# A change to a kernel

A Trainium2 kernel in raw Bass. Each change is traced through the code before it is run; then its result is given, and at the end why.

## The inputs

From the reference program:

~~~python
D_MODEL = 2048
BATCH = 1
SEQ = 256
DEPTH = 1
MIX_WIDTH = D_MODEL
ATTN_WIDTH = MIX_WIDTH // 2
LRU_WIDTH = MIX_WIDTH - ATTN_WIDTH
HEAD_DIM = 64
N_Q_HEADS = ATTN_WIDTH // HEAD_DIM
N_KV_HEADS = 4
Q_PER_KV = N_Q_HEADS // N_KV_HEADS
WINDOW = 128
BLOCK = 128
ROPE_THETA = 10000.0
LRU_BLOCK = 64
N_LRU_BLOCKS = LRU_WIDTH // LRU_BLOCK
CONV_WIDTH = 4
CONV_PAD_LEFT = 2
CONV_PAD_RIGHT = CONV_WIDTH - 1 - CONV_PAD_LEFT
LRU_C = 8.0
PEER_HEADS = 8
PEER_QDIM = 256
PEER_HALF = PEER_QDIM // 2
N_KEYS = 128
N_EXPERTS = N_KEYS * N_KEYS
PEER_TOPK = 16
PEER_CHUNK = 128
EPS = 1e-6
NEG = -1e30
Q_COLS = N_Q_HEADS * HEAD_DIM
KV_COLS = N_KV_HEADS * HEAD_DIM
IN_COLS = Q_COLS + 2 * KV_COLS + 2 * LRU_WIDTH
DEPTH_2 = 2
N_A_LAYERS = DEPTH_2 // 2
N_B_LAYERS = DEPTH_2 - N_A_LAYERS
SSD_EXPAND = 2
SSD_D_INNER = SSD_EXPAND * D_MODEL
SSD_HEAD_DIM = 64
SSD_N_HEADS = SSD_D_INNER // SSD_HEAD_DIM
SSD_N_GROUPS = 8
SSD_HEADS_PER_GROUP = SSD_N_HEADS // SSD_N_GROUPS
def setup_inputs(seed=0):
    out = dict(first_inputs(seed))
    for name, value in second_inputs(seed + 1).items():
        if name != "x":
            out[name + "_2"] = value
    return out
def setup_inputs(seed=0):
    import zlib
    import numpy as np
    out = dict(_drawn_inputs(seed))
    spreads = {}
    factors = {'sink': 8.0,
     'fwd_ba': 8.0,
     'fwd_bx': 8.0,
     'bwd_ba': 8.0,
     'bwd_bx': 8.0,
     'g_attn_out': 4.927,
     'g_lru_out': 5.356,
     'g_ffn': 8.0,
     'ada_b_2': 6.647,
     'ln_g_2': 3.938,
     'ln_b_2': 4.016,
     'a_conv_b_2': 8.0,
     'a_D_2': 8.0,
     'a_norm_g_2': 8.0}
    for name, (base, spread) in spreads.items():
        noise = np.random.default_rng([zlib.crc32(name.encode()), seed]).standard_normal(out[name].shape)
        drawn = base * np.exp(spread * noise) if base else spread * noise
        out[name] = __import__('jax').numpy.asarray(drawn.astype(out[name].dtype))
    for name, factor in factors.items():
        out[name] = (out[name] * factor).astype(out[name].dtype)
    return out
~~~

## The kernel

This version passes the check below. Parts that the changes do not touch are left out, as marked.

~~~python
from contextlib import ExitStack
import numpy as np
import concourse.bass as bass
from concourse import mybir
ALU = mybir.AluOpType
ACT = mybir.ActivationFunctionType
AX = mybir.AxisListType
F32 = mybir.dt.float32
F32R = mybir.dt.float32r
BF16 = mybir.dt.bfloat16
U32 = mybir.dt.uint32
ds = bass.ds
P = 128
S = 256
# ... lines 15 to 31 left out
ADA = 512
DI = 4096
SG, SN, SHEADS = 8, 128, 64
XC = DI // P
BC = XC + 2 * SG
# ... lines 37 to 64 left out
STREAM = [
# ... lines 66 to 68 left out
    ("xbc", 24), ("z", 16), ("a_out", 16), ("k2", 12), ("v2", 12), ("z2", 4), ("q2", 12), ("b_out", 4),
# ... lines 70 to 76 left out
ADA_STAGES = [("up1", 2), ("down0", 3), ("up2", 2), ("down1", 3), ("up3", 2), ("down3", 3),
              ("z", 3), ("a_out", 3), ("kv2", 3)]
ADA_SEGMENT = {"down0": 2, "down1": 4, "down3": 6, "z": 7, "a_out": 1, "kv2": 3}
# ... lines 80 to 88 left out
class Chain:
    def __init__(self, eng, sem):
        self.eng, self.sem, self.n = eng, sem, 0
# ... lines 92 to 98 left out
    def wait(self, back=0):
        n = self.n - back
        self.eng.wait_ge(self.sem, n if self.offset is None else self.offset + n)
# ... lines 102 to 104 left out
    def loop_from(self, j, first, per):
        self.start, self.per = self.n, per
        self.offset = j * per - first * per
# ... lines 108 to 111 left out
def build(nc, a, out):
    ctx = ExitStack()
    with ctx:
        def psum(name, shape, dt=F32):
            return ctx.enter_context(nc.psum_tensor(name, shape, dt))
        def sb(name, shape, dt=F32, group=None):
            return (group or ctx).enter_context(nc.sbuf_tensor(name, shape, dt))
        names = {}
        def sem(name):
            if name not in names:
                names[name] = ctx.enter_context(nc.semaphore(name))
            return names[name]
        PS = psum("PS", [P, 8, 512])
# ... lines 125 to 150 left out
        stat = sb("stat", [P, 16])
# ... lines 152 to 214 left out
        acc_up = sb("acc_up", [P, 2, ADA], F32, experts)
        acc_down = sb("acc_down", [P, 3, ADA], F32, experts)
        st2_hi = sb("st2_hi", [P, 2, S], F32R, experts)
        st2_lo = sb("st2_lo", [P, 2, S], F32R, experts)
        gate_sum = sb("gate_sum", [P, 2, EB, 8], F32, experts)
        experts.close()
        final = ExitStack()
        row = sb("row", [P, D], F32, final)
        final.close()
        peer.close()
        ssd = ExitStack()
        for_a = ExitStack()
        a_lo = sb("a_lo", [P, XC, S], F32R, for_a)
        a_gate = sb("a_gate", [P, D], F32, for_a)
        a_product = sb("a_product", [P, TT, TILE], F32, for_a)
        for_a.close()
        for_a = ExitStack()
        a_space = sb("a_space", [P, XC, S], F32, for_a)
        a_rows = sb("a_rows", [P, 2, D], F32, for_a)
        for_a.close()
        xbc = sb("xbc", [P, BC, S], F32, ssd)
        spreading = ExitStack()
        gate_space = sb("gate_space", [P, 2, D], F32, spreading)
        ada_a = sb("ada_a", [P, 3, ADA], F32, spreading)
        ada_acc_a = sb("ada_acc_a", [P, 3, ADA], F32, spreading)
        a_bn = sb("a_bn", [P, TT, 4, 6], F32, spreading)
        a_moments = sb("a_moments", [P, TT, 2], F32, spreading)
# ... lines 242 to 248 stand in the diff
        causal = sb("causal", [P, 384], F32, ssd)
        dts = sb("dts", [SHEADS, 2, S], F32, ssd)
        zt = sb("zt", [P, 2, S], F32, ssd)
        dtn = sb("dtn", [P, TT, SHEADS], F32, ssd)
        acn = sb("acn", [P, TT, SHEADS], F32, ssd)
        for_dt = ExitStack()
        w_dt = sb("w_dt", [P, KC, SHEADS], F32, for_dt)
        for_dt.close()
        sq = sb("sq", [P, 4, S], F32, ssd)
        for_dt = ExitStack()
        w_dt_hi = sb("w_dt_hi", [P, KC, SHEADS], F32R, for_dt)
        w_dt_lo = sb("w_dt_lo", [P, KC, SHEADS], F32R, for_dt)
        for_dt.close()
        cbm = sb("cbm", [P, 2, 384], F32, ssd)
        ex = sb("ex", [P, 4, 384], F32, ssd)
        ada_z = sb("ada_z", [P, 3, ADA], F32, ssd)
        ada_acc_z = sb("ada_acc_z", [P, 3, ADA], F32, ssd)
        rg = sb("rg", [P, SG * S], F32, ssd)
        decay_rows = sb("decay_rows", [P, 4, S], F32, ssd)
        decay_kept = nc.dram_tensor("decay_kept", (SHEADS, S), F32).ap()
        ssd.close()
        dil = ExitStack()
        k2T = sb("k2T", [P, DG * DH, S], F32, dil)
        v2n = sb("v2n", [P, TT, DG * DH * P], F32, dil)
        xt2_hi = sb("xt2_hi", [P, KC, S], F32R, dil)
        xt2_lo = sb("xt2_lo", [P, KC, S], F32R, dil)
        cd = sb("cd", [P, CD.n], F32, dil)
# ... lines 276 to 302 left out
        CHUNKS = {"down0": 0, "down1": 64, "down2": 128, "down3": 192, "a_out": 256}
# ... lines 304 to 315 left out
        def st(first, second, s):
            return (first if s < 2 else second)[:, s % 2, :]
# ... lines 318 to 342 left out
        def _(sp):
# ... lines 344 to 347 left out
            def weight(name, j, u, half=0):
                first = name == STREAM[0][0] and type(j) is int
                if not first:
                    sp.wait_ge(lo_done, 4 * (j + FIRST_BODY[name]) + u - 3)
                sp.dma_start(raw[:, u, :], tile_source(name, j, u, half)).then_inc(raw_loaded[u], 16)
            for name, n in STREAM:
                if name[:-1] == "down":
                    for half in range(2):
                        with sp.Fori(8 * half, 8 * half + 8) as j:
# ... lines 357 to 359 left out
                if name == "xbc":
                    with sp.Fori(0, 10) as j:
# ... lines 362 to 364 left out
                    sp.dma_start(decay_kept, dts[:, 1, :]).then_inc(sem("decay_stored"), 16)
                    with sp.Fori(10, n) as j:
# ... lines 367 to 374 left out
                with sp.Fori(start, n) as j:
# ... lines 376 to 384 left out
        def _(pool):
# ... lines 386 to 398 left out
            def lows(name, start=0, end=None):
                if start == 0:
                    pool.wait_ge(lo_done, 4 * (FIRST_BODY[name] + 1))
                with pool.Fori(start, end or NB[name]) as j:
# ... lines 403 to 415 left out
            def ada_tiles(stage, k, buffer):
                for q in range(3):
                    ada_tile(stage, ADA_SEGMENT[stage], k, q, q, buffer)
            for quarter in range(1, QUARTERS):
                with pool.Fori(0, 16) as k:
                    for slot, segment in enumerate((0, 5)):
                        ada_tile(f"up{quarter}", segment, k, quarter - 1, slot, ada)
                down = f"down{quarter - 1 if quarter < 3 else 3}"
                with pool.Fori(0, 16) as k:
                    ada_tiles(down, k, ada)
            pool.wait_ge(sem("peer_added"), 2 * QUARTERS)
            pool.dma_start(row[:, :], a["rows"][0].partition_broadcast(P)).then_inc(sem("rows_loaded"), 16)
            pool.dma_start(w_dt[:, :, :], a["w_dt"]).then_inc(sem("w_dt_loaded"), 16)
            pool.dma_start(causal[:, :], a["causal"]).then_inc(sem("w_dt_loaded"), 16)
            lows("xbc", 0, 14)
            pool.wait_ge(sem("decay_stored"), 16)
            for n in range(4):
                load_row(n)
            lows("xbc", 14)
            pool.wait_ge(sem("mod_done"), 6)
            ada_tiles("z", 0, ada_z)
            for n in range(4, SHEADS + 6):
                if n < SHEADS:
                    pool.wait_ge(sem("decays_read"), n - 3)
                    load_row(n)
                if n >= 6 and (n - 6) % 4 < 3 and (n - 6) // 4 < 15:
                    q = (n - 6) % 4
                    ada_tile("z", ADA_SEGMENT["z"], (n - 6) // 4 + 1, q, q, ada_z)
            pool.wait_ge(sem("sums_out"), SG)
# ... lines 445 to 453 stand in the diff
                pool.dma_start(a_rows[:, r, :], a["rows"][1 + r].partition_broadcast(P)).then_inc(sem("rows_loaded"), 16)
            pool.dma_start(cd[:, :], a["cd"]).then_inc(sem("distances_loaded"), 16)
            with pool.Fori(0, 16) as k:
                ada_tiles("kv2", k, ada_k)
            pool.wait_ge(tile_used, 4 * FIRST_BODY["b_out"])
            pool.dma_start(gate_row[:, :], gates_kept[1].partition_broadcast(P)).then_inc(sem("gate_loaded"), 16)
            pool.wait_ge(sem("head_product"), DH)
            for r in range(2):
                pool.dma_start(last_rows[:, r, :], a["rows"][3 + r].partition_broadcast(P))\
                    .then_inc(sem("rows_loaded"), 16)
        @block.tensor
        def _(pe):
            def three(o, w_h, w_l, x_h, x_l, start, stop):
                pe.matmul(o, w_h, x_h, start=start, stop=False, skip_group_check=True)
                pe.matmul(o, w_h, x_l, start=False, stop=False, skip_group_check=True)
                return pe.matmul(o, w_l, x_h, start=False, stop=stop, skip_group_check=True)
            def block_product(name, j, b, o, source=(xt_hi, xt_lo)):
                for h in range(2):
                    u = 2 * b + h
                    pe.wait_ge(lo_done, 4 * j + (4 * FIRST_BODY[name] + u + 1))
                    for k in range(8):
                        w = slice(k * P, k * P + P)
                        last = three(o, w_hi[:, u, w], w_lo[:, u, w],
                                     source[0][:, 8 * h + k, :], source[1][:, 8 * h + k, :],
                                     h == 0 and k == 0, h == 1 and k == 7)
                    last.then_inc(tile_used, 1)
            def channel_blocks(name, free, before):
                with pe.Fori(0, NB[name]) as j:
# ... lines 482 to 484 left out
            def turned_blocks(name, free, before, n, between=()):
# ... lines 486 to 497 left out
                for end, work in between:
                    if end > start:
                        with pe.Fori(start, end) as j:
# ... lines 501 to 505 left out
                with pe.Fori(start, NB[name]) as j:
# ... lines 507 to 509 left out
            def step_product():
                pe.wait_ge(sem("w_dt_split"), 2)
                for k in range(KC):
                    last = three(PS[0:SHEADS, 2, 0:S], w_dt_hi[:, k, :], w_dt_lo[:, k, :], xt_hi[:, k, :], xt_lo[:, k, :],
# ... lines 514 to 703 left out
            with pe.Fori(1, 12) as j:
# ... lines 705 to 712 left out
            with pe.Fori(12, 16) as j:
# ... lines 714 to 732 left out
            def up_stage(quarter, n_before):
# ... lines 734 to 747 left out
                with pe.Fori(1, 16) as j:
# ... lines 749 to 765 left out
            def down_stage(quarter, n_before, spreading, sums):
# ... lines 767 to 791 left out
                with pe.Fori(1, 7) as j:
# ... lines 793 to 804 left out
                with pe.Fori(9, 15) as j:
# ... lines 806 to 827 left out
            def turn_steps():
                pe.wait_ge(sem("decay_done"), 1)
                for tt in range(TT):
                    t = slice(tt * P, tt * P + P)
                    pe.transpose(PS[:, 3, tt * 64:tt * 64 + 64], dts[:, 0, t], ident[0:SHEADS, 0:SHEADS])
                    last = pe.transpose(PS[:, 3, P + tt * 64:P + tt * 64 + 64], dts[:, 1, t], ident[0:SHEADS, 0:SHEADS])
# ... lines 834 to 837 left out
                    pe.wait_ge(sem("xd_done"), 2 * g)
# ... lines 839 to 843 left out
            def cb_group(g):
                bank = 0 if g else 4
                if g:
                    pe.wait_ge(sem("xd_done"), 2 * g + 2)
                pe.matmul(PS[:, bank, 0:S], xbc[:, g + XC, 0:P], xbc[:, g + XC + SG, :],
                          start=True, stop=True, skip_group_check=True)
                pe.matmul(PS[:, bank, S:S + P], xbc[:, g + XC, P:S], xbc[:, g + XC + SG, P:S],
                          start=True, stop=True, skip_group_check=True).then_inc(sem("cb_product"), 1)
            def group_sum(g, bank=2):
# ... lines 853 to 855 left out
                pe.matmul(PS[:, bank, 0:S], ones, sq[:, 0, :], start=True, stop=True, skip_group_check=True)\
                    .then_inc(sem("group_summed"), 1)
            def first_group():
                pe.wait_ge(sem("conv_read"), 2 + XC + SG + 1)
# ... lines 860 to 868 left out
                    pe.wait_ge(sem("xd_done"), 2 * g + 2)
                if b >= 2:
                    pe.wait_ge(sem("y_added"), b - 1)
                heads = [(slice(64 * r, 64 * r + 64), (2 * b + r) % 8 * 64, (2 * b + r) % 4) for r in range(2)]
                for rows, k, m in heads:
                    pe.matmul(PS[rows, 5 + b % 2, 0:S], xd[:, g % 2, 0, k:k + 64], ex[:, m, 0:S], start=True, stop=False,
                              skip_group_check=True)
                for rows, k, m in heads:
                    pe.matmul(PS[rows, 5 + b % 2, P:S], xd[:, g % 2, 1, k:k + 64], ex[:, m, S:S + P],
                              start=False, stop=True, skip_group_check=True).then_inc(sem("y_product"), 1)
            for n in range(SHEADS):
                g, k = divmod(n, 8)
                h, b = n % 2, n // 2
                if h == 0 and b >= 2:
                    pe.wait_ge(sem("z_taken"), b - 1)
                pe.wait_ge(lo_done, 4 * FIRST_BODY["z"] + n + 1)
                for kk in range(8):
                    w = slice(kk * P, kk * P + P)
                    last = three(PS[:, z_bank[b % 2], 0:S], w_hi[:, n % 4, w], w_lo[:, n % 4, w],
                                 xt_hi[:, 8 * h + kk, :], xt_lo[:, 8 * h + kk, :],
                                 h == 0 and kk == 0, h == 1 and kk == 7)
                last.then_inc(tile_used, 1)
                if h:
                    y_pair(b)
                if n == 0:
                    pe.wait_ge(sem("ssd_ready"), 1)
                    pe.wait_ge(dve_free, 2 + DVE_BLOCKS["xbc"] + BC)
                if k == 0 and g + 1 < SG:
# ... lines 897 to 903 stand in the diff
                if i < XC:
                    pieces = [(i, g * 512, 2 * tt + g, tt) for tt in range(TT) for g in range(2)]
                else:
                    part, pair = divmod(i - XC, XC // 2)
                    pieces = [(2 * pair + k, k * 512, 4 + 2 * part + tt, tt) for k in range(2) for tt in rows]
                pe.wait_ge(stage_lo_done, CHUNKS["a_out"] + pieces[-1][0] + 1)
                for chunk, c, bank, tt in pieces:
                    y_h, y_l = (st_hi, st_lo) if chunk < 2 else (a_hi, a_lo)
                    t, o = slice(tt * P, tt * P + P), PS[:, bank, :]
                    pe.matmul(o, y_h[:, chunk, t], w_hi[:, i % 4, c:c + 512], start=chunk == 0, stop=False,
                              skip_group_check=True)
                    pe.matmul(o, y_l[:, chunk, t], w_hi[:, i % 4, c:c + 512], start=False, stop=False,
                              skip_group_check=True)
                    last = pe.matmul(o, y_h[:, chunk, t], w_lo[:, i % 4, c:c + 512], start=False, stop=chunk == XC - 1,
                                     skip_group_check=True)
                return last
            def turn_gates():
                pe.wait_ge(sem("mod_done"), 9)
                for n in range(2):
                    last = pe.transpose(PS[0:KC, 7, n * P:n * P + P], mod[:, 48 * n + 32:48 * n + 48], ident)
                last.then_inc(sem("gates_turned"), 1)
            pe.wait_ge(sem("cb_done"), SG)
            pe.wait_ge(sem("xd_done"), 2 * SG)
            pe.wait_ge(sem("sums_out"), SG - 1)
            for i in range(4 * NB["a_out"] - 2):
                if i == XC:
                    pe.wait_ge(sem("z_taken"), XC)
                    pe.wait_ge(sem("sums_out"), SG)
                if i == XC + XC // 2:
# ... lines 933 to 939 stand in the diff
                    ada_sum("z", 3, ada_acc_z)
                if i == 6:
                    turn_gates()
            norm_tile(62, (0,))
            norm_tile(63, (0,)).then_inc(sem("first_rows"), 1)
            norm_tile(62, (1,)).then_inc(tile_used, 1)
            norm_tile(63, (1,)).then_inc(tile_used, 1)
            turn(3)
            turned_blocks("k2", act_free, ACT_BLOCKS["k2"], 3)
            ada_sum("a_out", 3, ada_acc_a)
            pe.wait_ge(act_free, 2 + ACT_BLOCKS["k2"] + 24)
            def turn_shifted(c):
                if c >= 4:
                    pe.wait_ge(xt_lo_done, 4 * KC + c - 3)
                for tt in range(TT):
                    last = pe.transpose(PS[:, 4 + c % 4, tt * P:tt * P + P], X[:, tt, c * P:c * P + P], ident)
                last.then_inc(xt_turned, 1)
            for g in range(2 * DG):
                if g >= 2:
                    pe.wait_ge(sem("v2_out"), g - 1)
                def between(i):
                    t = 8 * g + i
                    if t == 21:
                        pe.wait_ge(sem("mod_done"), 10)
                        ada_sum("kv2", 3, ada_acc_k)
                    if 26 <= t < 26 + KC:
                        if t == 26:
                            pe.wait_ge(sem("x4_done"), 1)
# ... lines 968 to 1055 left out
        def _(act):
            def high(body, u, first=False):
                act.wait_ge(raw_loaded[u], 16 * (body + 1))
                if not first:
                    act.wait_ge(tile_used, 4 * body + u - 3)
                act.activation(w_hi[:, u, :], raw[:, u, :], ACT.Copy).then_inc(hi_done, 1)
            def bodies(name, evac=None, start=0, n=None, last=False):
                n = NB[name] if n is None else n
                with act.Fori(start, start + n) as j:
# ... lines 1065 to 1091 left out
            def first_root():
                act.activation(stat[:, 10:11], stat[:, 11:12], ACT.Sqrt)
# ... lines 1094 to 1096 left out
            for tt in range(TT):
                act.wait_ge(x_loaded[tt], 16)
                act.activation(PS[:, 0:4, :].rearrange("p b n -> p (b n)"), X[:, tt, :], ACT.Square,
                               accum_out=stat[:, tt:tt + 1]).then_inc(sem("x_squared"), 1)
                act.wait_ge(sem("x_squared"), tt + 1)
            act.wait_ge(params_loaded, 16)
            root(stat[:, 2:4], stat[:, 0:2], 1.0 / D, "eps").then_inc(sem("rms_root"), 1)
            def first_high(c):
                if c % 4 == 2:
                    high(0, c // 4, first=True)
            turned(0, lambda c: pc[:, PC["g_mix"] + c:PC["g_mix"] + c + 1], ahead=first_high)
            act.wait_ge(sem("lam_ready"), 1)
            act.activation(spl[:, 1, :], spl[:, 1, :], ACT.Exp).then_inc(sem("lam_exp"), 1)
# ... lines 1110 to 1123 left out
            def decays(step):
# ... lines 1125 to 1127 left out
                if step % (2 * LC) < LC:
                    act.activation(aa[:, dr, c, :], rr[:, dr, c, :], ACT.Exp,
# ... lines 1130 to 1168 left out
            def probs(n):
# ... lines 1170 to 1172 left out
                act.activation(sm[:, n, 1, :], sm[:, n, 1, :], ACT.Exp).then_inc(sem("sink_exp"), 1)
                for i in range(4):
                    last = act.activation(pr[:, i, :], sc[:, i, :], ACT.Exp, bias=sm[:, n, 0, i:i + 1],
# ... lines 1176 to 1183 left out
            def row_squares(tt):
                act.wait_ge(sem("attn_out"), 4 * tt + 4)
                act.activation(y_scrap, yn[:, tt, :], ACT.Square, accum_out=stat[:, tt:tt + 1])\
# ... lines 1187 to 1207 left out
            root(stat[:, 2:4], stat[:, 0:2], 1.0 / QC, "eps").then_inc(sem("rms_root"), 1)
# ... lines 1209 to 1219 left out
            def half_squares(tt, half, before=0):
                act.wait_ge(sem("x_half"), before + 2 * half + tt + 1)
                act.activation(PS[:, 2 * tt:2 * tt + 2, :].rearrange("p b n -> p (b n)"),
                               X[:, tt, half * TILE:half * TILE + TILE], ACT.Square,
                               accum_out=stat[:, 14 * half + tt:14 * half + tt + 1]).then_inc(sem("x_squared"), 1)
# ... lines 1225 to 1240 left out
            root(stat[:, 2:4], stat[:, 0:2], 1.0 / D, "eps").then_inc(sem("rms_root"), 1)
# ... lines 1242 to 1259 left out
            act.activation(pick[:, :, :], pick[:, :, :], ACT.Exp).then_inc(sem("pick_exp"), 1)
# ... lines 1261 to 1270 left out
            def up_stage(quarter):
# ... lines 1272 to 1277 left out
                with act.Fori(0, 15) as j:
# ... lines 1279 to 1291 left out
            def down_stage(quarter, more=False):
# ... lines 1293 to 1297 left out
                with act.Fori(0, 7) as j:
# ... lines 1299 to 1305 left out
                with act.Fori(9 if quarter == 3 else 8, 15) as j:
# ... lines 1307 to 1312 left out
                        stage_hid(quarter + 1, u, u)
            up_stage(1)
            down_stage(0)
            up_stage(2)
            down_stage(1)
            up_stage(3)
            down_stage(2, more=True)
            down_stage(3)
            half_squares(0, 1, 4)
            high(FIRST_BODY["xbc"], 2)
            half_squares(1, 1, 4)
            act.wait_ge(sem("sums_added"), 2)
            root(stat[:, 2:4], stat[:, 0:2], 1.0 / D, "eps").then_inc(sem("rms_root"), 1)
            high(FIRST_BODY["xbc"], 3)
            act.wait_ge(sem("mod_done"), 6)
            act.wait_ge(sem("gain_done"), 1)
            balanced(2, gain, mod[:, 0:KC])
            act.sem_inc(sem("conv_read"), 2)
            def silu(i, b):
                act.wait_ge(sem("conv_done"), i + 1)
                act.activation(one(xbc, i), cbuf[:, b, :], ACT.Silu,
                               bias=pc[:, ds(i + PC["a_conv_b"], 1)]).then_inc(sem("conv_read"), 1)
            def convolved_body(j):
                for u in range(4):
                    high(j + (FIRST_BODY["xbc"] + 1), u)
                    if u >= 2:
                        silu(2 * j + (u - 2), u - 2)
            act.wait_ge(sem("w_dt_loaded"), 32)
# ... lines 1341 to 1347 stand in the diff
                convolved_body(j)
            act.wait_ge(sem("decay_done"), 1)
            act.wait_ge(sem("dt_turned"), 1)
            act.activation(dtn[:, :, :].rearrange("p a s -> p (a s)"), PS[:, 3, 0:P], ACT.Copy)
            act.activation(acn[:, :, :].rearrange("p a s -> p (a s)"), PS[:, 3, P:2 * P], ACT.Copy)\
                .then_inc(sem("dtn_done"), 1)
            with act.Fori(8, NB["xbc"]) as j:
                convolved_body(j)
            act.wait_ge(sem("conv_read"), BC + 2)
            act.wait_ge(sem("dtn_done"), 1)
            act.sem_inc(sem("ssd_ready"), 1)
            def decay_exp(n):
                act.wait_ge(sem(f"decay_loaded{n % 4}"), 16 * (n // 4 + 1))
                if n >= 4:
                    act.wait_ge(sem("y_product"), n // 2 * 2 - 2)
                e, row = ex[:, n % 4, :], decay_rows[:, n % 4, :]
                act.activation(e[:, 0:S], row, ACT.Relu, scale=-1.0, bias=acn[:, 0, n:n + 1])
                act.activation(e[:, S:384], row[:, P:S], ACT.Relu, scale=-1.0, bias=acn[:, 1, n:n + 1])\
                    .then_inc(sem("decays_read"), 1)
                act.wait_ge(sem("decays_read"), n + 1)
                act.activation(e, e, ACT.Exp, scale=-1.0).then_inc(sem("decays_taken"), 1)
            def squares(g, chunks, gated):
                act.wait_ge(sem("y_gated"), gated)
                return act.activation(sq[:, chunks, :], xbc[:, 4 * g + chunks.start:4 * g + chunks.stop, :], ACT.Square)
            decay_exp(0)
            for n in range(SHEADS):
                g, k = divmod(n, 8)
                if n + 1 < SHEADS:
                    decay_exp(n + 1)
                high(FIRST_BODY["z"] + n // 4 + 1, n % 4)
                if n % 2:
                    b = n // 2
                    act.wait_ge(tile_used, 4 * FIRST_BODY["z"] + n + 1)
                    if b >= 2:
                        act.wait_ge(sem("y_gated"), b - 1)
                    act.activation(zt[:, b % 2, :], PS[:, z_bank[b % 2], 0:S], ACT.Tanh, scale=0.5).then_inc(act_free, 1)
                if k == 3 and g:
                    squares(g - 1, slice(0, 4), 4 * g).then_inc(sem("group_squared"), 1)
                if n == 57:
                    act.wait_ge(sem("root_inverted"), 4)
                    act.activation(rg[:, 0:4 * S], rg[:, 0:4 * S], ACT.Sqrt).then_inc(sem("group_root"), 1)
                if n == 61:
                    act.wait_ge(sem("ssd_normed"), 2)
                    for s in range(2):
                        act.activation(st_hi[:, s, :], xbc[:, s, :], ACT.Copy).then_inc(stage_hi_done, 1)
                if n == 62:
                    squares(SG - 1, slice(0, 2), XC - 2)
            squares(SG - 1, slice(2, 4), XC).then_inc(sem("group_squared"), 1)
            f = FIRST_BODY["a_out"]
            act.wait_ge(tile_used, 4 * f)
            for i in range(4 * NB["a_out"]):
                for c in ((2, 3) if i == 0 else (i + 3,)):
                    if c < XC:
                        act.wait_ge(sem("ssd_normed"), c + 1)
                        act.activation(a_hi[:, c, :], xbc[:, c, :], ACT.Copy).then_inc(stage_hi_done, 1)
                high(f + 1 + i // 4, i % 4)
                if i == 4:
                    act.wait_ge(sem("root_inverted"), SG)
                    act.activation(rg[:, 4 * S:], rg[:, 4 * S:], ACT.Sqrt).then_inc(sem("group_root"), 1)
                if i == 7:
                    act.wait_ge(sem("gates_turned"), 1)
                    act.activation(gate_t[:, :, :], PS[0:KC, 7, 0:2 * P].rearrange("p (n c) -> p n c", c=P), ACT.Copy)\
                        .then_inc(sem("gates_out"), 1)
            act.wait_ge(sem("ln_moments"), 1)
            root(stat[:, 6:8], a_moments[:, :, 1], 1.0, "ln_eps").then_inc(sem("ln_root"), 1)
            act.wait_ge(sem("ln_scale"), 1)
            def normed_columns(c):
                if c in PIECE_AT:
                    columns = slice(PIECE_AT[c] * 512, PIECE_AT[c] * 512 + 512)
                    act.activation(X[:, 0, columns], X[:, 0, columns], ACT.Identity, scale=stat[:, 8:9], bias=stat[:, 2:3])\
                        .then_inc(sem("x_normed"), 1)
            balanced(3, pc[:, PC["ln_g"]:PC["ln_g"] + KC], pc[:, PC["ln_b"]:PC["ln_b"] + KC], normed_columns)
            bodies("k2", lambda i, b: act.activation(
                one(k2T, i), PS[:, b, 0:S], ACT.Copy).then_inc(act_free, 1))
            f = FIRST_BODY["v2"]
            def values_out(g):
                act.wait_ge(tile_used, 4 * f + 8 * g + 8)
# ... lines 1425 to 1452 left out
            def head_exp(h):
                act.wait_ge(sem("head_max"), h + 1)
                act.activation(sc2[:, 0:384], sc2[:, 0:384], ACT.Exp, bias=sm2[:, h % 2, 2:3],
                               accum_out=sm2[:, h % 2, 4:5])
                act.activation(sc2[:, 384:1152], sc2[:, 384:1152], ACT.Exp, bias=sm2[:, h % 2, 3:4],
# ... lines 1458 to 1490 left out
            root(stat[:, 6:8], moments[:, :, 1], 1.0, "ln_eps").then_inc(sem("ln_root"), 1)
        @block.vector
        def _(dve):
# ... lines 1494 to 1498 left out
            def bodies(name, evac=None):
                with dve.Fori(0, NB[name]) as j:
# ... lines 1501 to 1509 left out
            def banks(first, n):
                return PS[:, first:first + n, :].rearrange("p b n -> p (b n)")
# ... lines 1512 to 1524 left out
                        dve.wait_ge(xt_lo_done, KC * n + c - 1)
                    link.post(dve.tensor_scalar(xtmp[:, c % 2, :], PS[:, c % 8, 0:S], scale(c), bias(c),
                                                ALU.mult, ALU.add))
                shifted(0)
                for c in range(KC):
                    if c + 1 < KC:
                        shifted(c + 1)
                    link.wait(1 if c + 1 < KC else 0)
                    dve.tensor_tensor(xt_lo[:, c, :], xtmp[:, c % 2, :], xt_hi[:, c, :].bitcast(F32), ALU.subtract)\
                        .then_inc(xt_lo_done, 1)
            def balanced(n, scale, bias, ahead=None):
                for c in range(KC):
                    if ahead:
                        ahead(c)
                    if c % 2 == 0:
                        dve.wait_ge(xt_hi_done, KC * n + c + 1)
                        if c:
                            dve.wait_ge(xt_lo_done, KC * n + c - 1)
                        link(dve.tensor_scalar(xtmp[:, 0, :], PS[:, c % 8, 0:S], scale[:, c:c + 1], bias[:, c:c + 1],
                                               ALU.mult, ALU.add))
                    else:
                        dve.wait_ge(sem("xt_full"), 8 * (n - 2) + c // 2 + 1)
                        dve.wait_ge(xt_hi_done, KC * n + c + 1)
                    dve.tensor_tensor(xt_lo[:, c, :], xtmp[:, c % 2, :], xt_hi[:, c, :].bitcast(F32), ALU.subtract)\
                        .then_inc(xt_lo_done, 1)
            def row_norms(n):
                dve.wait_ge(sem("rms_root"), n)
                link(dve.reciprocal(stat[:, 12:14], stat[:, 2:4]))
# ... lines 1553 to 1573 stand in the diff
                    part()
            def convolve(o, src, weight, centre):
                link(dve.tensor_scalar(o, src, weight(centre), None, ALU.mult))
                for t in range(4):
                    d = t - centre
                    if d < 0:
                        link(dve.scalar_tensor_tensor(o[:, -d:S], src[:, 0:S + d], weight(t), o[:, -d:S], ALU.mult, ALU.add))
                    if d > 0:
                        link(dve.scalar_tensor_tensor(o[:, 0:S - d], src[:, d:S], weight(t), o[:, 0:S - d], ALU.mult, ALU.add))
            dve.memset(stat[:, 11:12], 1.0).then_inc(sem("root_operand"), 1)
            dve.sem_inc(dve_free, 2)
            dve.wait_ge(consts_loaded, 16)
            dve.wait_ge(params_loaded, 16)
            row_norms(1)
            def first_low(c):
                if c % 4 == 3:
                    low(0, c // 4)
            turned(0, lambda c: pc[:, PC["g_mix"] + c:PC["g_mix"] + c + 1], ahead=first_low)
            lam = pc[:, PC["lam"]:PC["lam"] + 2 * LC]
            link(dve.tensor_scalar(spl[:, 0, :], lam, -1.0, None, ALU.mult))
            dve.scalar_tensor_tensor(spl[:, 1, :], lam, -1.0, lam, ALU.mult, ALU.min).then_inc(sem("lam_ready"), 1)
            dve.wait_ge(sem("lam_exp"), 1)
            softplus(spl[:, 5, :], spl[:, 0, :], spl[:, 1, :], spl[:, 2, :], spl[:, 3, :], spl[:, 4, :])
            link(dve.tensor_scalar(half_b[:, :], pc[:, PC["gate_b"]:PC["gate_b"] + 4 * LC], 0.5, None, ALU.mult))
            link(dve.tensor_scalar(spl[:, 6, :], spl[:, 5, :], 8.0, None, ALU.mult))
            dve.tensor_scalar(spl[:, 7, :], spl[:, 5, :], -8.0, None, ALU.mult).then_inc(sem("spl_done"), 1)
            def recurrent(i, b):
                convolve(one(convT, i), PS[:, b, 0:S], lambda t: pc[:, ds(4 * i + (PC["conv_w"] + t), 1)], 2)
# ... lines 1602 to 1728 left out
            dve.tensor_tensor(stat[:, 0:2], stat[:, 0:2], stat[:, 14:16], ALU.add).then_inc(sem("sums_added"), 1)
# ... lines 1730 to 1799 left out
            def key_rows(n, n_before, base, r, first=False):
                if not first:
                    dve.wait_ge(sem("gates_spread"), n + (n_before + 1))
                def match(o, first, w, row):
                    shape = [P, 4, w, 2]
                    return dve.tensor_tensor(o, iota2[:, first:first + w, :].unsqueeze(1).to_broadcast(shape),
# ... lines 1806 to 1830 left out
            def mod_add(first, n, column, sums):
                dve.wait_ge(sem("ada_summed"), sums)
                return dve.tensor_tensor(mod[:, first:first + n], PS[:, 7, column:column + n],
                                         pc[:, PC["ada_b"] + first:PC["ada_b"] + first + n], ALU.add)
            def up_stage(quarter, n_before, next_spread=None):
# ... lines 1836 to 1846 left out
                with dve.Fori(0, 3) as j:
# ... lines 1848 to 1851 left out
                with dve.Fori(3, 15) as j:
# ... lines 1853 to 1885 left out
            def down_stage(quarter, n_before=0, spreading=False, sums=None, products=True, next_spread=None, more=False):
# ... lines 1887 to 1902 left out
                first = 1 if spreading else 3
                with dve.Fori(0, first) as j:
# ... lines 1905 to 1911 left out
                with dve.Fori(first, 7) as j:
# ... lines 1913 to 1915 left out
                with dve.Fori(8, 15) as j:
# ... lines 1917 to 1942 left out
            for r in range(2):
                key_rows(r, 0, 0, r, first=True)
            dve.wait_ge(lo_done, 4 * (FIRST_BODY["up0"] + POOL_BODIES + 1))
            with dve.Fori(POOL_BODIES, NB["up0"]) as j:
# ... lines 1947 to 1958 left out
            dve.tensor_tensor(stat[:, 0:2], stat[:, 0:2], stat[:, 14:16], ALU.add).then_inc(sem("sums_added"), 1)
# ... lines 1960 to 1963 left out
            link(dve.tensor_copy(rstd3, stat[:, 12:14]))
            dve.wait_ge(sem("gain_done"), 1)
            def last_down_work(c):
                if c == 8:
                    low(FIRST_BODY["xbc"], 3)
                if c in (10, 12):
                    ada_product("down3", 15, c // 2 - 4, ada, acc_down)
            balanced(2, gain, mod[:, 0:KC], last_down_work)
            dve.wait_ge(sem("w_dt_high"), 1)
            for half in range(2):
                k = slice(half * 8, half * 8 + 8)
                dve.tensor_tensor(w_dt_lo[:, k, :], w_dt[:, k, :], w_dt_hi[:, k, :].bitcast(F32), ALU.subtract)\
                    .then_inc(sem("w_dt_split"), 1)
            def convolved_body(j):
                for b in range(2):
                    i = 2 * j + b
                    dve.wait_ge(tile_used, 4 * j + (4 * FIRST_BODY["xbc"] + 2 * b + 2))
                    dve.wait_ge(sem("conv_read"), i + 1)
                    convolve(cbuf[:, b, :], PS[:, b, 0:S], lambda t: pc[:, ds(4 * i + (PC["a_conv_w"] + t), 1)], 3)
                    dve.sem_inc(dve_free, 1)
                    dve.sem_inc(sem("conv_done"), 1)
            def rows_scaled(tt):
                dve.wait_ge(sem("rows_loaded"), 16)
                dve.scalar_tensor_tensor(X[:, tt, :], X[:, tt, :], rstd3[:, tt:tt + 1],
                                         row[:, :], ALU.mult, ALU.mult).then_inc(sem("x3_done"), 1)
            hp = slice(0, SHEADS)
            convolved_body(0)
            dve.wait_ge(sem("dt_product"), 1)
            link(dve.tensor_scalar(dtt[:, 1, :], PS[hp, 2, 0:S], pc[hp, PC["dt_bias"]:PC["dt_bias"] + 1], None, ALU.add))
            dve.scalar_tensor_tensor(dtt[:, 0, :], dtt[:, 1, :], -1.0, dtt[:, 1, :], ALU.mult, ALU.min).then_inc(sem("dt_abs"), 1)
# ... lines 1994 to 2008 stand in the diff
                rows_scaled(tt)
            with dve.Fori(6, 22) as j:
                link.loop_from(j, 6, 8)
                convolved_body(j)
            link.end(16)
            def scaled_group(g):
                dve.wait_ge(sem("xs_turned"), g + 1)
                if g >= 2:
                    dve.wait_ge(sem("y_product"), 8 * (g - 1))
                for tt in range(TT):
                    dve.tensor_tensor(xd[:, g % 2, tt, :].rearrange("p (h d) -> p h d", d=64),
                                      PS[:, (0 if g else 5) + tt, :].rearrange("p (h d) -> p h d", d=64),
                                      dtn[:, tt, 8 * g:8 * g + 8].unsqueeze(2).to_broadcast([P, 8, 64]), ALU.mult)\
                        .then_inc(sem("xd_done"), 1)
            def masked_group(g):
                dve.wait_ge(sem("cb_product"), g + 1)
                dve.tensor_tensor(cbm[:, g % 2, :], PS[:, 0 if g else 4, 0:384], causal[:, :], ALU.mult)\
                    .then_inc(sem("cb_done"), 1)
            dve.wait_ge(sem("dtn_done"), 1)
            scaled_group(0)
            dve.wait_ge(sem("w_dt_loaded"), 32)
            masked_group(0)
            with dve.Fori(22, NB["xbc"]) as j:
                link.loop_from(j, 22, 8)
                convolved_body(j)
            link.end(2)
            dve.wait_ge(sem("ssd_ready"), 1)
            link(dve.memset(ada_acc_z[:, :, :], 0.0))
# ... lines 2037 to 2059 left out
            def inverted_sum(g, bank=2):
                dve.wait_ge(sem("group_summed"), g + 1)
# ... lines 2062 to 2071 left out
            def chunk_low(c):
                dve.wait_ge(stage_hi_done, CHUNKS["a_out"] + c + 1)
# ... lines 2074 to 2081 left out
            for n in range(SHEADS):
# ... lines 2083 to 2085 left out
                if n + 1 < SHEADS:
# ... lines 2087 to 2090 left out
                if n == 63:
                    inverted_sum(SG - 2)
# ... lines 2093 to 2097 left out
                if k == 2 and g + 1 < SG:
# ... lines 2099 to 2101 left out
                if k == 6 and g + 1 < SG:
                    masked_group(g + 1)
                if k == 7 and g and g < SG - 1:
# ... lines 2105 to 2110 left out
            chunk_sums(SG - 1)
# ... lines 2112 to 2117 left out
            f = FIRST_BODY["a_out"]
            A_PARTS = ((0, 1024, 0, 2), (1024, 512, 4, 1), (1536, 512, 6, 1))
            def part_product(part, tt):
                first, n, bank, step = A_PARTS[part]
# ... lines 2122 to 2126 left out
                link(dve.tensor_tensor(a_product[:, tt, 0:n], banks(bank + step * tt, step), a_gate[:, first:first + n], ALU.mult))
            def part_added(part, tt):
                first, n, bank, step = A_PARTS[part]
                x = X[:, tt, first:first + n]
                link(dve.scalar_tensor_tensor(x, x, ALPHA, a_product[:, tt, 0:n], ALU.mult, ALU.add))
            def part_moments(part, tt):
                first, n, bank, step = A_PARTS[part]
                for c in range(first // 512, (first + n) // 512):
# ... lines 2135 to 2141 left out
            products_at = [int(i >= 4 and i < 62 and i % 6 != 5) for i in range(4 * NB["a_out"])]
            for i in range(4 * NB["a_out"]):
# ... lines 2144 to 2150 left out
                if i == 2:
                    inverted_sum(SG - 1, 5)
# ... lines 2153 to 2156 left out
                for _ in range(products_at[i]):
                    ada_product("a_out", products // 3, products % 3, ada_a, ada_acc_a)
# ... lines 2159 to 2170 left out
            link(dve.reciprocal(stat[:, 8:10], stat[:, 6:8]))
            dve.scalar_tensor_tensor(stat[:, 2:4], a_moments[:, :, 0], -1.0, stat[:, 8:10], ALU.mult, ALU.mult)\
                .then_inc(sem("ln_scale"), 1)
            def normed_columns(c):
                if c in PIECE_AT:
                    columns = slice(PIECE_AT[c] * 512, PIECE_AT[c] * 512 + 512)
                    dve.tensor_scalar(X[:, 1, columns], X[:, 1, columns], stat[:, 9:10], stat[:, 3:4], ALU.mult, ALU.add)\
# ... lines 2178 to 2193 left out
            def product_bodies(name, start, end, first_k):
                with dve.Fori(start, end) as j:
# ... lines 2196 to 2314 left out
            link(dve.tensor_scalar(stat[:, 2:4], moments[:, :, 0], -1.0, None, ALU.mult))
            dve.wait_ge(sem("rows_loaded"), 80)
            def centred(tt, half):
                c = slice(half * TILE, half * TILE + TILE)
                link.post(dve.scalar_tensor_tensor(X[:, tt, c], X[:, tt, c], stat[:, 2 + tt:3 + tt], last_rows[:, 0, c],
                                                   ALU.add, ALU.mult))
            def finished(tt, half):
                c = slice(half * TILE, half * TILE + TILE)
                dve.scalar_tensor_tensor(X[:, tt, c], X[:, tt, c], stat[:, 8 + tt:9 + tt], last_rows[:, 1, c],
# ... lines 2324 to 2327 left out
            link(dve.reciprocal(stat[:, 8:10], stat[:, 6:8]))
# ... lines 2329 to 2335 left out
def lay_out(i):
# ... lines 2337 to 2360 left out
    o["w_dt"] = c(a_in[:, DI + BC * P:].reshape(KC, P, SHEADS).transpose(1, 0, 2))
    w = i["a_out_w_2"][0].reshape(XC, P, D)
    narrow = w[:, :, TILE:].reshape(XC // 2, 2, P, 2, 512).transpose(3, 0, 2, 1, 4).reshape(XC, P, TILE)
    o["a_out"] = c(np.concatenate([w[:, :, :TILE], narrow]))
# ... lines 2365 to 2447 left out
~~~

## The check

Each version is built for the chip and then run in the instruction-level simulator with its race detector on. The run must end, and the outputs must be finite and agree with the reference within bounds. A version can fail by a data race, a semaphore race, a deadlock, NaN or inf, wrong values, a read of memory that it has not written, or a refusal by the build. The simulator fills memory that was never written with NaN and refuses most reads of bytes that still belong to an earlier tile.

## Change 1, to the kernel above

~~~diff
--- before.py
+++ after.py
@@ -242,7 +242,8 @@
         gate_t = sb("gate_t", [KC, 2, P], F32, spreading)
         spreading.close()
         stepping = ExitStack()
-        dtt = sb("dtt", [SHEADS, 5, S], F32, stepping)
+        dtt = sb("dtt", [SHEADS, 3, S], F32, stepping)
+        dtp = PS[0:SHEADS, 4:6, :].rearrange("p b (i s) -> p (b i) s", s=S)
         cbuf = sb("cbuf", [P, 2, S], F32, stepping)
         stepping.close()
         xd = sb("xd", [P, 2, TT, 512], F32, ssd)
@@ -445,9 +446,11 @@
             ada_tiles("a_out", 0, ada_a)
             pool.wait_ge(sem("gates_out"), 1)
             pool.dma_start(gates_kept.rearrange("n (c p) -> c n p", p=P), gate_t[:, :, :]).then_inc(sem("gates_stored"), 16)
+            for k in (1, 2):
+                ada_tiles("a_out", k, ada_a)
             pool.wait_ge(sem("gates_stored"), 16)
             pool.dma_start(a_gate[:, :], gates_kept[0].partition_broadcast(P)).then_inc(sem("gate_loaded"), 16)
-            with pool.Fori(1, 16) as k:
+            with pool.Fori(3, 16) as k:
                 ada_tiles("a_out", k, ada_a)
             pool.wait_ge(sem("ln_moments"), 1)
             for r in range(2):
@@ -897,7 +900,7 @@
                     turn_group(g + 1)
                 if k == 4 and g + 1 < SG:
                     cb_group(g + 1)
-                if k == (6 if g + 1 < SG else 5) and g:
+                if k == 6 and g:
                     group_sum(g - 1)
             def norm_tile(i, rows=range(TT)):
                 pe.wait_ge(lo_done, 4 * FIRST_BODY["a_out"] + i + 1)
@@ -933,7 +936,7 @@
                     pe.wait_ge(sem("y_added"), XC)
                     pe.wait_ge(sem("gates_out"), 1)
                 norm_tile(i).then_inc(tile_used, 1)
-                if i == 1:
+                if i == 3:
                     pe.wait_ge(sem("y_added"), XC - 1)
                     group_sum(SG - 1, 5)
                     pe.wait_ge(sem("z_taken"), XC - 1)
@@ -1341,7 +1344,7 @@
             act.activation(w_dt_hi[:, :, :], w_dt[:, :, :], ACT.Copy).then_inc(sem("w_dt_high"), 1)
             convolved_body(0)
             act.wait_ge(sem("dt_abs"), 1)
-            act.activation(dtt[:, 0, :], dtt[:, 0, :], ACT.Exp).then_inc(sem("dt_exp"), 1)
+            act.activation(dtp[:, 0, :], dtt[:, 0, :], ACT.Exp).then_inc(sem("dt_exp"), 1)
             act.activation(stat[0:SHEADS, 12:13], pc[0:SHEADS, PC["a_log"]:PC["a_log"] + 1], ACT.Exp)\
                 .then_inc(sem("dt_exp"), 1)
             with act.Fori(1, 8) as j:
@@ -1553,21 +1556,24 @@
                 for tt in range(TT):
                     last = dve.tensor_scalar(diag[:, tt, :], ident, stat[:, 12 + tt:13 + tt], None, ALU.mult)
                 last.then_inc(sem("diag_done"), 1)
-            def softplus_parts(o, x, e, t1, t2, t3):
+            def softplus_parts(o, x, e, t1, t2, t3, twin=None):
                 def first():
                     link(dve.tensor_scalar(t1, e, 2.0, None, ALU.add))
                     link(dve.reciprocal(t1, t1))
+                    if twin is not None:
+                        link(dve.tensor_tensor(twin, t1, e, ALU.mult))
                     link(dve.tensor_tensor(t1, t1, e, ALU.mult))
-                    link(dve.tensor_tensor(t2, t1, t1, ALU.mult))
+                    link(dve.tensor_tensor(t2, t1, t1 if twin is None else twin, ALU.mult))
                     link(dve.tensor_scalar(t3, t2, 1.0 / 17, None, ALU.mult))
                     for n in range(15, 9, -2):
                         link(dve.scalar_tensor_tensor(t3, t3, 1.0 / n, t2, ALU.add, ALU.mult))
                 def second():
                     for n in range(9, 1, -2):
                         link(dve.scalar_tensor_tensor(t3, t3, 1.0 / n, t2, ALU.add, ALU.mult))
-                    link(dve.scalar_tensor_tensor(t3, t3, 1.0, t1, ALU.add, ALU.mult))
-                    link(dve.tensor_scalar(t1, x, 0.0, None, ALU.max))
-                    link(dve.scalar_tensor_tensor(o, t3, 2.0, t1, ALU.mult, ALU.add))
+                    other = t1 if twin is None else twin
+                    link(dve.scalar_tensor_tensor(t3, t3, 1.0, other, ALU.add, ALU.mult))
+                    link(dve.tensor_scalar(other, x, 0.0, None, ALU.max))
+                    link(dve.scalar_tensor_tensor(o, t3, 2.0, other, ALU.mult, ALU.add))
                 return first, second
             def softplus(*operands):
                 for part in softplus_parts(*operands):
@@ -1994,15 +2000,16 @@
             convolved_body(1)
             mod_add(36, 12, 0, 6).then_inc(sem("mod_done"), 1)
             dve.wait_ge(sem("dt_exp"), 2)
-            first, second = softplus_parts(dts[:, 0, :], dtt[:, 1, :], dtt[:, 0, :], dtt[:, 2, :], dtt[:, 3, :], dtt[:, 4, :])
+            first, second = softplus_parts(dts[:, 0, :], dtt[:, 1, :], dtp[:, 0, :], dtt[:, 0, :], dtp[:, 2, :], dtt[:, 2, :],
+                                           dtp[:, 1, :])
             first()
             convolved_body(2)
             second()
             link(dve.tensor_scalar(stat[hp, 13:14], stat[hp, 12:13], -1.0, None, ALU.mult))
             convolved_body(3)
-            link(dve.tensor_scalar(dtt[:, 2, :], dts[:, 0, :], stat[hp, 13:14], None, ALU.mult))
-            link(dve.memset(dtt[:, 3, :], 1.0))
-            dve.tensor_tensor_scan(dts[:, 1, :], dtt[:, 3, :], dtt[:, 2, :], 0.0, ALU.mult, ALU.add)\
+            link(dve.tensor_scalar(dtp[:, 0, :], dts[:, 0, :], stat[hp, 13:14], None, ALU.mult))
+            link(dve.memset(dtt[:, 0, :], 1.0))
+            dve.tensor_tensor_scan(dts[:, 1, :], dtt[:, 0, :], dtp[:, 0, :], 0.0, ALU.mult, ALU.add)\
                 .then_inc(sem("decay_done"), 1)
             for tt in range(TT):
                 convolved_body(4 + tt)
~~~

### Trace

1. Hunks, in the diff's order.
 - `dtt` shrinks from 5 to 3 slots of 256 fp32, `dtp` becomes a view of PSUM banks 4 and 5, and `cbuf` and `xd` are allocated after it.
 - Pool queue: `ada_tiles("a_out", 1..2)` moves before the `gates_stored` wait, and the loop starts at 3.
 - PE: the last `group_sum(g - 1)` moves from k == 5 to k == 6 (bank 2).
 - PE: `group_sum(SG - 1, 5)` moves from i == 1 to i == 3 (bank 5).
 - ACT: Exp writes `dtp[:, 0, :]`.
 - DVE: `softplus_parts` gains `twin`.
 - DVE: its step call, the decay product, the memset and the scan use mixed `dtt`/`dtp` slots.

2. View `dtp`: `"p b (i s) -> p (b i) s"` with s=256 gives slots 0 and 1 in bank 4 and slots 2 and 3 in bank 5, on partitions 0 to 63. All are fp32. The Trainium skill's PSUM page allows ScalarE and VectorE 4-byte writes there, so the Exp output is legal.

3. Does any VectorE instruction take two PSUM tensors? That page says the second would read as zeros. The bindings are t1=`dtt 0`, e=`dtp 0`, t2=`dtp 2`, t3=`dtt 2`, twin=`dtp 1`, x=`dtt 1`.
 - `twin = t1*e` and `t1 = t1*e` each take one PSUM input.
 - `t2 = t1*twin` takes SBUF and PSUM.
 - `t3 = (t3+1/n)*t2` takes SBUF and PSUM.
 - `(t3+1)*other` and the final `t3*2+other` each take one.
 - The scan reads `dtt 0` and `dtp 0`, again one.
 
 The twin holds the same value as t1, so the arithmetic is the same. Calls without `twin` are unchanged. Each link posts and waits between dependent steps.

4. Liveness of the slots. `e` is last read by `t1 = t1*e` in `first()`. `dtp 0` is rewritten only after `second()`. `dtt 0` (t1) is last read by `t2 = t1*twin`, and its memset to 1.0 comes later. ACT's Exp reads `dtt 0` before `dt_exp`, and DVE waits `dt_exp` 2 before rewriting it. This closes.

5. Who else uses banks 4 and 5 then? `balanced(2)` reads `PS[:, c % 8, 0:S]`, so c=12 and 13 are its last uses of them. DVE finishes those before `dt_abs`, which ACT awaits, and ACT's own part precedes. The convolution reads banks 0 and 1, the step product bank 2, the turns bank 3 and `mod_add` bank 7. The first group's PE writes to banks 4 and 5 follow `conv_read >= 2 + XC + SG + 1` = 2+32+8+1 = 43, long after the scan at body 3. That is ordered through silu of the later bodies.

6. Addresses. `spreading` closes, then `stepping` opens, allocates `dtt` and `cbuf`, closes, and `xd` is allocated next with nothing between them, so `xd` starts where `dtt` starts. Call that byte 0 per partition.
 - Before: `dtt` is 5*256*4 = 5120 bytes, so `cbuf` is 5120 to 7168.
 - After: `dtt` is 3072 bytes, so `cbuf[:, 0]` is 3072 to 4096 and `cbuf[:, 1]` is 4096 to 5120.
 - `xd` is [2, 2, 512] fp32 = 8192 bytes. `xd[:, 0]` is 0 to 4096 and `xd[:, 1]` is 4096 to 8192.
 
 The 64-partition `dtt` still reserves its bytes on every partition.

7. Is `cbuf` alive when `xd` is first written? DVE runs bodies 6 to 21, then `dve.wait_ge(sem("dtn_done"), 1)`, `scaled_group(0)`, `masked_group(0)`, and then `with dve.Fori(22, NB["xbc"])`, with bodies 22 and 23 (BC = 48 chunks, two per body). So group 0 of `xd` is written while the convolution still has two bodies to go. Before the change `xd[:, 0]` ended at 4096 and `cbuf` began at 5120, so they were disjoint. After it, `xd[:, 0, 1, 256:512]` is exactly `cbuf[:, 0, :]`.

8. Does a wait still separate the readers? Body 21 writes `cbuf[:, 0]` for i=42, then increments `conv_done`; ACT reads it in `silu(42, 0)`. The waits DVE passes before the tt=1 write of `scaled_group(0)` are:
 - the wait for i=43, `conv_read >= 44`. Since `conv_read` starts with 2, silu(i) brings it to i+3, so 44 covers silu(41);
 - `dtn_done`, which ACT raises before body 8;
 - `xs_turned >= 1`, raised by PE for the first group, whose printed wait is `conv_read >= 43`, covering silu(40). Some lines of that function are left out, but 40 is the last chunk this group needs (g + XC + SG = 40).
 
 None of these covers silu(42). `conv_read >= 45` first appears in body 22 at i=44, after the `xd` write. ACT's read of `cbuf[:, 0]` and DVE's write to the same bytes are therefore unordered.

9. The other direction on the same bytes. Body 22 writes i=44 and body 23 writes i=46 into `cbuf[:, 0]`, on DVE after `scaled_group(0)` in its program. These replace the xd columns 256 to 511 of tt=1 for group 0. `y_pair` later multiplies `xd[:, 0, 1, k:k + 64]` for heads 4 to 7, and its `xd_done` wait does not rebuild them. Those `xd` values are wrong even if silu(42) happened to finish early. `cbuf[:, 1]` meets `xd[:, 1]`, which `scaled_group(1)` writes only in the heads loop, after `ssd_ready` follows `conv_read >= BC + 2`; that half closes.

10. Pool hunk: trips k=0, 1, 2, then 3 to 15 keep the order 0 to 15 of tiles. The `gates_stored` wait still precedes the broadcast read of `gates_kept[0]`. The inner waits of `ada_tile` are left out.

11. `group_sum` hunks. At n=62 the sum of group 6 now precedes DVE's `inverted_sum(SG - 2)` at n == 63, and its squares are issued at n=59. The final sum comes after `norm_tile(3)`, which needs `stage_lo_done` 256+4. DVE's chunk_low order around i == 2 is left out, while ACT issues highs of chunks 2 and 3 at i == 0. Bank 5 is not among banks 0 to 3 used by tiles with i < XC. No failure is shown here, and this place comes after the xbc stage.

12. Weighing. The PSUM operands are legal and the slot lifetimes close. Moving `cbuf` down 2048 bytes puts it on `xd[:, 0]`, which is written while `cbuf` is in use. The unordered pair, ACT silu(42) against the tt=1 write of `scaled_group(0)`, is met first and is missing an ordering edge on every schedule. The clobbered `xd` values would follow later. The forecast is a data race in SBUF.

Verdict before the run: it fails with a data race (chance of passing: 4 in 100).

### Result

The version failed with a data race.

~~~text
RaceCondition: Single-core race (core 0)
WRITE(xd) without proper synchronization with prior op READ(cbuf) which is Activation instruction #1400, but this WRITE is only synchronized with Activation instructions through #1396.
Prior Instruction I-15599 : ACT Activation out=[dt.float32@xbc_set:R[Activation_tmp_15597][[12288, 128], [1, 256]]] in=[dt.float32@cbuf_set:[[512, 128], [1, 256]], dt.float32@pc_set:R[Activation_tmp_15591][[607, 128], [1, 1]], 1, 0] func=ActivationFunctionType.Silu  update:S[conv_read]++1
Current Instruction I-21129 : DVE TensorTensor out=[dt.float32@xd_set+512:[[2048, 128], [1, 512]]] in=[dt.float32@PS_set+3072:[[4096, 128], [1, 512]], dt.float32@dtn_set+64:[[128, 128], [1, 8], [0, 64]]] op=AluOpType.mult  update:S[xd_done]++1
~~~

## Trying a fix

Steps 6 to 9 hold: ACT #1400 is silu(42), and the WRITE at `xd_set+512` is tt=1, synchronized only through #1396. A 1024-byte gap starts `cbuf` at 4096, past `xd[:, 0]`; a wait alone leaves the clobber. The delayed `group_sum` also exposes `sq` to ACT's squares.

~~~diff
--- before.py
+++ after.py
@@ -245,4 +245,5 @@
         dtt = sb("dtt", [SHEADS, 3, S], F32, stepping)
         dtp = PS[0:SHEADS, 4:6, :].rearrange("p b (i s) -> p (b i) s", s=S)
+        step_gap = sb("step_gap", [P, S], F32, stepping)
         cbuf = sb("cbuf", [P, 2, S], F32, stepping)
         stepping.close()
@@ -1395,4 +1396,5 @@
                         act.activation(st_hi[:, s, :], xbc[:, s, :], ACT.Copy).then_inc(stage_hi_done, 1)
                 if n == 62:
+                    act.wait_ge(sem("group_summed"), SG - 1)
                     squares(SG - 1, slice(0, 2), XC - 2)
             squares(SG - 1, slice(2, 4), XC).then_inc(sem("group_squared"), 1)
~~~

`cbuf` now ends at 6144, inside the 8192 bytes of `xd`, and meets only `xd[:, 1]`, written after `ssd_ready`. At n=62 ACT's `tile_used` wait precedes `group_sum(6)` in PE's order, so `group_summed >= 7` now protects `sq`; its squares were issued at n=59, so no cycle is expected. The main risk is a deadlock at the sum delayed to i == 3, since DVE awaits it at i == 2 and its chunk order is left out. Chance of passing: 77 in 100.

The patched version passed the check.

The pass confirms that the gap and the wait, run together, leave nothing for the check to report. Neither was tested alone, so the `sq` race is read from the code, and the patched version was not run on a chip. It cures the fault. `cbuf` ends at 6144 instead of 5120, and ACT's squares of group 7 come after the sum of group 6. Restoring k == 5 for the last group would also order `sq`.

## Why change 1 failed

Bytes that a later tensor reuses need two things: every access to the old data ordered before the new writer, and no later write of the old tensor while the new data is live (code; the first also from the message). Before the change `cbuf` and `xd[:, 0]` did not need either, because `cbuf` began at 5120 and `xd[:, 0]` ended at 4096; `cbuf` met only `xd[:, 1]`, which is written after `ssd_ready`.

For `sq`, a wait on a tile covers only the matmuls that PE issues up to that tile. The sum of group 6 used to stand before tile 62, inside that cover.

A chip is harmed by the first fault: the Trainium skill's architecture page says engines are ordered only by semaphores, and bodies 22 and 23 would overwrite stored `xd` values anyway (not run).

The trace in hindsight. Steps 6 to 8 decided it. The overwrite of step 9 is gone from the patched version too, since `cbuf` now shares bytes only with `xd[:, 1]`.

Step 11 is false in "No failure is shown here" as far as the sum of group 6 goes. It moved from n=61 to n=62 on PE, behind tile 62. ACT at n=62 overwrites `sq[:, 0:2]`, and its `high` wait reaches only 4·F+63 tiles, F being `FIRST_BODY["z"]`: that covers tile 62, not the later matmul reading `sq[:, 0, :]`. The patch's `group_summed` >= SG - 1 = 7 waits for exactly that sum. No run showed this race, since the first one stopped the check.

The other delayed sum, at i == 3, caused no deadlock in the passing run. Step 8 rests partly on left-out `xs_turned` lines; the message settles that doubt.

To carry over. When a buffer in a closed group changes size or place, recompute the addresses of its neighbours against what is allocated over them next, and check their last readers and writers. When a matmul moves past a tile, check whether a wait on that tile protected its operand.
